# A change to a kernel

A Trainium2 kernel in Tile. Each change is traced through the code before it is run; then its result is given, and at the end why.

## The inputs

From the reference program:

~~~python
D_MODEL = 1024
BATCH = 1
SEQ = 1024
DEPTH = 1
DEC_BATCH = 8
DEC_SEQ = 8
PAST_LEN = 8192
PAGE_SIZE = 128
ATTN_HEADS = 8
ATTN_KV_HEADS = 2
GROUP = ATTN_HEADS // ATTN_KV_HEADS
HEAD_DIM = 64
ATTN_WIDTH = ATTN_HEADS * HEAD_DIM
KV_WIDTH = ATTN_KV_HEADS * HEAD_DIM
WINDOW = 128
ATTN_SCALE = HEAD_DIM ** -0.5
HGRN_HEADS = 4
HGRN_DK = 128
HGRN_DV = (D_MODEL - ATTN_WIDTH) // HGRN_HEADS
HGRN_KW = HGRN_HEADS * HGRN_DK
HGRN_VW = HGRN_HEADS * HGRN_DV
CHUNK = 64
D_MIX = ATTN_WIDTH + HGRN_VW
D_IN = ATTN_WIDTH + 2 * KV_WIDTH + 2 * HGRN_KW + 2 * HGRN_VW
D_FF = ((8 * D_MODEL // 3 + 127) // 128) * 128
ALPHA = (2.0 * DEPTH) ** 0.25
BETA = (8.0 * DEPTH) ** -0.25
LN_EPS = 1e-5
RMS_EPS = 1e-6
kernel_name = "hymba_hgrn2_swa_sink_macaron_deepnorm_step"
_first_inputs = setup_inputs
_narrow_inputs = setup_inputs
~~~

The reference program's inputs, by name, type and shape:

~~~text
x_prompt: float32 [1, 1024, 1024]
x_sample: float32 [8, 8, 1024]
state_hgrn: float32 [1, 8, 4, 128, 128]
cache_win_k: float32 [1, 8, 128, 2, 64]
cache_win_v: float32 [1, 8, 128, 2, 64]
ln1_g: float32 [1, 1024]
ln1_b: float32 [1, 1024]
ffn1_w13: float32 [1, 1024, 5632]
ffn1_w2: float32 [1, 2816, 1024]
w_in: float32 [1, 1024, 2816]
lb_param: float32 [2, 512]
attn_sink: float32 [1, 8]
attn_norm_g: float32 [1, 512]
hgrn_norm_g: float32 [1, 512]
w_out: float32 [1, 1024, 1024]
ln2_g: float32 [1, 1024]
ln2_b: float32 [1, 1024]
ffn2_w13: float32 [1, 1024, 5632]
ffn2_w2: float32 [1, 2816, 1024]
ln3_g: float32 [1, 1024]
ln3_b: float32 [1, 1024]
~~~

## The kernel

This version passes the check below. Parts that the changes do not touch are left out, as marked.

~~~python
from contextlib import ExitStack
import numpy as np
import concourse.bass as bass
import concourse.tile as tile
from concourse import mybir
F32 = mybir.dt.float32
F32R = mybir.dt.float32r
I32 = mybir.dt.int32
AF = mybir.ActivationFunctionType
ALU = mybir.AluOpType
PSUM = bass.MemoryType.PSUM
T = 1088
P = 128
KD = 8
# ... lines 15 to 20 left out
def win_perm():
    cols=[]
    for j in range(4): cols+=list(range(j*64,j*64+64))+list(range((4+j)*64,(4+j)*64+64))
    return np.array(cols+list(range(512,2816)))
# ... lines 25 to 46 left out
    d['sink']=c(np.concatenate([np.broadcast_to(sk,(128,8)),sk[(np.arange(128)//8)%8][:,None]],1))
    d['ln3']=c(np.stack([f(i['ln3_g'])[0],f(i['ln3_b'])[0]]))
    d['ident']=np.eye(128,dtype=np.float32)
    return d
VC=dict(l1g=0,l1b=8,l2g=16,l2b=24,ag=32,hg=36,lb=40)
def const_arrays():
    q=np.arange(128)[:,None]; kc=np.arange(256)[None]
    d=q+128-kc
    dd=np.where((d>=0)&(d<128),-d,-1e30).astype(np.float32)
    lm=np.zeros((128,7,64),np.float32)
    for li,m in enumerate(LEV):
        for r in range(64):
            i=r//m
            lm[2*m*i:2*m*i+m,li,r]=1
    p=np.arange(128); bb=p//64; h=(p//8)%8; t=p%8
    key=np.arange(128)
    dist=128+t[:,None]-key[None]
    sl=8*np.array(SLOPES)[h]
    sb=np.full((128,4,192),-1e30,np.float32)
    v=(dist<128)
    sb[:,:,:128]=np.where(v,-sl[:,None]*dist,-1e30)[:,None]
    for g in range(4):
        for pp in range(128):
            b=2*g+bb[pp]
            for tk in range(8):
                dd2=t[pp]-tk
                if dd2>=0: sb[pp,g,128+8*b+tk]=-sl[pp]*dd2
    l32=np.concatenate([np.tile(lm[:32,li,:16],(4,1)) for li in range(5)]+[np.tile(np.eye(32,dtype=np.float32),(4,1))],1)
    em=np.zeros((64,4),np.float32)
    em[np.arange(64),np.arange(64)//8%4]=1
    return dict(dd=dd,lm=lm.reshape(128,448),l32=l32,sb=sb.reshape(128,768),em=em)
ENGINES = {mybir.EngineType.PE, mybir.EngineType.DVE, mybir.EngineType.Activation, mybir.EngineType.Pool, mybir.EngineType.SP}
U8 = mybir.dt.uint8
LEV = (1, 2, 4, 8, 16, 32, 64)
SLOPES = [2.0 ** -(h + 1) for h in range(8)]
NHL = 8
NRAW = 7
class Clock:
    HOP = 50.0
    def __init__(s):
        s.free = dict(DVE=0.0, ACT=0.0, POOL=0.0, SP=0.0)
        s.bus = 0.0
        s.wrote = {}
        s.used = {}
        s.held = {}
        s.tags = {}
    @staticmethod
    def span(ap):
        p = ap.ap
        st = abs(p[0][0])
        if str(ap.space).endswith(bass.MemoryType.DRAM):
            return ap.offset, ap.offset + sum(abs(a) * (b - 1) for a, b in p) + 1
        o = ap.offset % st if st else ap.offset
        return o, o + sum(abs(a) * (b - 1) for a, b in p[1:]) + 1
    def there(s, ap):
        lo, hi = s.span(ap)
        return max((t for a, b, t in s.wrote.get(ap.name, ()) if a < hi and b > lo), default=0.0)
    def write(s, ap, t):
        lo, hi = s.span(ap)
        s.wrote[ap.name] = [x for x in s.wrote.get(ap.name, ()) if x[0] < lo or x[1] > hi] + [(lo, hi, t)]
        s.use(ap, t)
    def use(s, ap, t):
        s.used[ap.name] = max(s.used.get(ap.name, 0.0), t)
    def fresh(s, ap, tag, bufs):
        q = s.tags.setdefault(tag, [])
        q.append(ap.name)
        if len(q) > bufs:
            t = s.used.get(q.pop(0), 0.0)
            s.wrote[ap.name] = [(0, 1 << 30, t)]
            s.held[ap.name] = t
        return ap
    def soonest(s, tag, bufs, n=1):
        q = s.tags.get(tag, [])
        i = len(q) + n - 1 - bufs
        return s.used.get(q[i], 0.0) if 0 <= i < len(q) else 0.0
    def run(s, e, cost, outs, ins):
        t = max([s.free[e]] + [s.there(x) + s.HOP for x in ins + outs]) + cost
        s.free[e] = t
        for x in ins:
            s.use(x, t)
        for x in outs:
            s.write(x, t)
        for x in ins + outs:
            s.held[x.name] = t
    def dma(s, out, in_):
        t = max(s.free["SP"], s.there(in_) + s.HOP, s.there(out) + s.HOP) + 450.0
        s.free["SP"] = t
        n = 1
        for a, b in out.ap:
            n *= b
        s.bus = max(s.bus, t + 800.0) + n * 4 / 330.0
        s.use(in_, s.bus)
        s.write(out, s.bus + 600.0)
COST = dict(
    DVE=lambda op, n: 160.0 + 0.62 * n if op in ("tensor_scalar", "tensor_copy", "memset") else 150.0 + 1.05 * n,
    ACT=lambda op, n: 195.0 + 0.78 * n,
    POOL=lambda op, n: 100.0 + 0.85 * n if op == "memset" else 340.0 if n == 1 else 190.0 + 2.7 * n,
)
class Watch:
    def __init__(s, clock, name, engine):
        s.clock = clock
        s.name = name
        s.engine = engine
    def __getattr__(s, op):
        f = getattr(s.engine, op)
        def g(*a, **k):
            r = f(*a, **k)
            if op == "dma_start":
                s.clock.dma(a[0], a[1])
# ... lines 156 to 162 left out
            s.clock.run(s.name, cost, outs, aps)
            return r
        return g
class Engines:
    def __init__(s, clock, nc):
        s.vector = Watch(clock, "DVE", nc.vector)
        s.scalar = Watch(clock, "ACT", nc.scalar)
        s.gpsimd = Watch(clock, "POOL", nc.gpsimd)
        s.sync = Watch(clock, "SP", nc.sync)
# ... lines 172 to 179 left out
class Item:
    def __init__(self, loads, conv, frees, hl=1, rows=0, ok=None, spare=0):
        self.ok = ok
        self.spare = spare
        self.loads = loads
# ... lines 185 to 201 left out
class Ker:
    def __init__(s, tc):
        s.tc = tc
        s.clock = Clock()
        s.nc = Engines(s.clock, tc.nc)
# ... lines 207 to 210 left out
        s.live = 0
# ... lines 212 to 217 left out
        s.left = []
# ... lines 219 to 221 left out
    def pools(s, ctx):
# ... lines 223 to 225 left out
        s.wr = E(tc.tile_pool(name="wr", bufs=NRAW))
        s.wh = E(tc.tile_pool(name="wh", bufs=NHL))
        s.cst = E(tc.tile_pool(name="cst", bufs=1))
        s.tmp = E(tc.tile_pool(name="tmp", bufs=8))
        s.sm = E(tc.tile_pool(name="sm", bufs=3))
        s.mx = E(tc.tile_pool(name="mx", bufs=1))
        s.dram = E(tc.tile_pool(name="dram", bufs=1, space=bass.MemoryType.DRAM))
        s.pm = E(tc.tile_pool(name="pm", bufs=3, space=PSUM))
        s.ps = E(tc.tile_pool(name="ps", bufs=5, space=PSUM))
# ... lines 235 to 244 left out
    def pt(s, b):
        return s.clock.fresh(s.pm.tile([P, 512], F32, tag="pm", name=s.nm(b)), "pm", 3)
    def st(s, b):
        return s.clock.fresh(s.ps.tile([P, 512], F32, tag="ps", name=s.nm(b)), "ps", 5)
    def t2(s, b, w=512):
        return s.clock.fresh(s.tmp.tile([P, 576], F32, tag="t2", name=s.nm(b)), "t2", 8)[:, :w]
    def smt(s, b, w):
        return s.sm.tile([P, w], F32, tag=b, bufs=1 if w == 64 or b[:2] in ("lb", "lt") else 2 if b in ("dg", "Ts", "Tc", "hss", "hgp", "hgr", "hgt", "hr5") else 3, name=s.nm(b))
    def pe(s, out, lhsT, rhs, cost):
        c = s.clock
        t = max(s.t, c.there(lhsT) + c.HOP, c.there(rhs) + c.HOP, c.held.get(out.name, 0.0) + c.HOP)
# ... lines 256 to 272 left out
    def mm3(s, ps, pieces, xs):
        last = len(pieces) - 1
        for i, ((wh, wl), (xh, xl)) in enumerate(zip(pieces, xs)):
# ... lines 276 to 280 left out
    def add(s, gen, delay=0.0, rank=1, soft=False):
# ... lines 282 to 286 left out
    def stage(s, d):
# ... lines 288 to 291 left out
        else:
            if lat is None or isinstance(lat, float):
                d.ready = s.t + (lat or 0.0)
            else:
                d.banks = 0
                d.ready = 0.0
                for x in lat if isinstance(lat, tuple) else (lat,):
                    if isinstance(x, int):
                        d.banks = x
                    else:
                        d.ready = max(d.ready, s.clock.there(x) + 100.0)
                return
            d.banks = 0
    def due(s, d):
        return max(d.ready, s.clock.soonest("ps", 5, d.banks) if d.banks else 0.0)
    def poll(s, most=3):
        while s.stores and s.stores[0][0] <= s.t:
            s.stores.pop(0)[1]()
        for d in list(s.sides):
            if most and s.due(d) <= s.t and not (d.soft and s.clock.free["DVE"] > s.t + 800.0):
# ... lines 312 to 325 left out
        while s.stores:
            s.stores.pop(0)[1]()
    def store(s, dst, src, rows=0, delay=4200.0, then=None):
        def f():
            s.nc.sync.dma_start(dst, src)
            s.drop(rows)
            if then:
                then()
        e = (s.t + delay, f)
        s.stores.append(e)
        s.stores.sort(key=lambda x: x[0])
        return e
    def flush(s, e):
        if e in s.stores:
            s.stores.remove(e)
            e[1]()
    def room(s, n):
        while s.live + n > NROWS:
            if s.stores:
                s.stores.pop(0)[1]()
                continue
            if not s.sides:
                raise AssertionError(("rows", s.live, n))
            r = [x for x in s.sides if s.due(x) <= s.t] or [min(s.sides, key=s.due)]
            s.t = max(s.t, s.due(r[0]))
            s.stage(r[0])
    def rel(s, n):
        s.hl_soon += n
        s.hl_rel += n
    def prepare(s, units):
        s.queue = [(u, i, p) for u, (items, fn) in enumerate(units) for i, p in enumerate(items)]
        s.ready = {}
        s.nxt = s.ld = 0
        s.raw_live = 0
    def load_ahead(s, most=2):
        while most and s.ld < len(s.queue) and s.queue[s.ld][0] <= s.unit + 4:
            it = s.queue[s.ld][2]
            if s.raw_live + len(it.loads) > NRAW or (it.ok and not it.ok()):
                return
            s.load(it)
            most -= bool(it.loads)
    def load(s, it):
        while it.ok and not it.ok():
            s.stores.pop(0)[1]()
        for f in it.loads:
            f()
        s.raw_live += len(it.loads)
        s.ld += 1
    def fetch(s):
        u, i, it = s.queue[s.nxt]
        if it.hl and s.hl_live + it.hl > s.hl_cap():
            s.hl_live -= s.hl_soon
            s.hl_soon = 0
        if it.rows:
            s.room(it.rows)
        while s.ld <= s.nxt:
            s.load(s.queue[s.ld][2])
        s.hl_live += it.hl
        assert s.hl_live <= s.hl_cap(), "weight tiles"
        n = len(s.late)
        s.ready[u, i] = it.conv()
        def free():
            s.raw_live -= it.frees
        if len(s.late) > n:
            e = s.late[-1]
            f = e.pop()
            e.append(lambda: (f(), free()))
        else:
            free()
        s.nxt += 1
    def may_fetch(s, u):
        if s.nxt >= len(s.queue) or s.queue[s.nxt][0] > u:
            return False
        it = s.queue[s.nxt][2]
        return s.hl_live + it.hl <= s.hl_cap() and (not it.rows or s.live + it.rows + it.spare <= NROWS)
    def run(s, units):
        for u, (items, fn) in enumerate(units):
            s.unit = u
            s.hl_live -= s.hl_soon
            s.hl_soon = 0
            while s.nxt < len(s.queue) and s.queue[s.nxt][0] <= u:
                while s.hl_live >= s.hl_cap():
                    s.need_hl()
                if s.queue[s.nxt][1] >= 4:
                    break
                s.load_ahead()
                s.finish()
                s.fetch()
            cur = Lazy(s, u)
            h0 = s.hl_rel
            for _ in fn(cur):
                soon, s.hl_soon = s.hl_soon, 0
                s.finish()
                s.load_ahead()
                while s.may_fetch(u + 3):
                    hl = s.queue[s.nxt][2].hl
                    s.fetch()
                    if hl:
                        break
                s.hl_live -= soon
                s.poll()
            s.hl_soon += sum(it.hl for it in items) - (s.hl_rel - h0) - len(s.left)
        s.hl_live -= s.hl_soon
        s.hl_soon = 0
    def hl_cap(s):
        return NHL - max(s.as_live, s.hl_keep)
    def need_hl(s):
        assert s.sides, "weight tiles"
        r = [x for x in s.sides if s.due(x) <= s.t] or [min(s.sides, key=s.due)]
        s.t = max(s.t, s.due(r[0]))
        s.stage(r[0])
        s.hl_live -= s.hl_soon
        s.hl_soon = 0
    def raw(s):
        return s.clock.fresh(s.wr.tile([P, 4, P], F32, tag="raw", name=s.nm("raw")), "raw", NRAW)
    def hilo(s, src, nb=4, now=True):
        nc = s.nc
        hl = s.clock.fresh(s.wh.tile([P, 2, 4, P], F32R, tag="hl", name=s.nm("hl")), "hl", NHL)
        steps = [
            lambda: nc.scalar.copy(hl[:, 0, :nb], src),
            lambda: nc.vector.tensor_tensor(hl[:, 1, :nb], src, hl[:, 0, :nb].bitcast(F32), ALU.subtract),
        ]
        if now:
            steps.pop(0)()
        s.late.append(steps)
        return hl
    def finish(s, all=False):
        while s.late:
            for e in list(s.late):
                e.pop(0)()
                if not e:
                    s.late.remove(e)
            if not all:
                return
    def loader(s, box, ap, dst=None):
        def f():
            r = s.raw()
            box.append(r)
            s.nc.sync.dma_start(r if dst is None else dst(r), ap)
        return f
    def piece(s, ap, nb=4):
        box = []
        return Item([s.loader(box, ap, lambda r: r[:, :nb])], lambda: s.hilo(box.pop()[:, :nb], nb), 1)
    def split(s, hi, lo, src):
        nc = s.nc
        nc.scalar.copy(hi, src)
        nc.vector.tensor_tensor(lo, src, hi.bitcast(F32), ALU.subtract)
    def yv(s, k, c0, n):
        g = int(c0 >= 512)
        o = c0 - 512 * g
        return s.Yg[g][k // 2][:, k % 2, o : o + n]
    def y_rows(s, g):
        s.Yg[g] = [s.blk(F32, "Y", 2, 2 * GRP[g][1]) for r in range(4)]
    def src4(s, g, kp):
        q = GRP[g][1]
        a, b = s.Yg[g][kp], s.Yg[g][kp + 2]
        return a[:, :, :q], a[:, :, q:], b[:, :, :q], b[:, :, q:]
    def put(s, g, name, kp, src):
        nc = s.nc
        q = GRP[g][1]
        x = s.blk(F32R, name, 2, 2, q)
        s.X.setdefault((g, name), {})[kp] = x
        return [
            lambda: nc.scalar.copy(x[:, 0], src),
            lambda: nc.vector.tensor_tensor(x[:, 1], src, x[:, 0].bitcast(F32), ALU.subtract),
        ]
    def sums(s, g, kp):
        nc = s.nc
        q = GRP[g][1]
        b11, b12, b21, b22 = s.src4(g, kp)
        def tmp(b):
            return s.t2(b, 2 * q).rearrange("p (k n) -> p k n", k=2)
        t = [tmp(f"T{i + 1}") for i in range(4)]
        late = []
        def go():
            for e in list(late):
                e.pop(0)()
                if not e:
                    late.remove(e)
        for i, (a, b) in enumerate(((b12, b11), (b22, t[0]), (b22, b12), (b21, t[1]))):
            nc.vector.tensor_tensor(t[i], a, b, ALU.subtract)
            go()
            late.append(s.put(g, f"T{i + 1}", kp, t[i]))
            yield 1400.0
        while late:
            go()
            yield 700.0
    def direct(s, g, names, kps=(0, 1)):
        late = []
        for name in names:
            for kp in kps:
                e = s.put(g, name, kp, s.src4(g, kp)[("B11", "B12", "B21", "B22").index(name)])
                e.pop(0)()
                if late:
                    late.pop()()
                late = e
                yield 700.0
# ... lines 523 to 527 left out
    def blocks1(s):
# ... lines 529 to 534 left out
        s.Yg[1] = None
        s.blocks0 = s.add(s.sums0(), 0.0)
        yield 0.0
    def sums0(s):
# ... lines 539 to 542 left out
        s.Yg[0] = None
# ... lines 544 to 583 left out
    def start(s):
        nc = s.nc
        s.Yg = [None, None]
        s.X = {}
        s.y_rows(0)
        s.unit = 0
        def ld(q, r):
            nc.sync.dma_start(s.Yg[0][r][:, :, q * 256 : (q + 1) * 256], s.x_src(r, q * 256, 256))
        def load1():
            s.load(s.queue[s.ld][2])
        load1()
        ld(0, 0)
        ld(0, 1)
        load1()
        ld(0, 2)
        ld(0, 3)
        load1()
        load1()
        for r in range(4):
            ld(1, r)
# ... lines 604 to 612 left out
        for r in range(4):
            nc.sync.dma_start(s.Yg[1][r], s.x_src(r, 512, 576))
# ... lines 615 to 617 left out
    def rsqrt(s, v, b, w, n, mul, eps):
# ... lines 619 to 628 left out
        for _ in range(3):
            if w == 1:
                e.tensor_scalar(t, r, r, hp, ALU.mult, ALU.mult)
                e.tensor_scalar(r, t, 1.5, r, ALU.subtract, ALU.mult)
            else:
                e.tensor_tensor(t, r, r, ALU.mult)
                e.tensor_tensor(t, t, hp, ALU.mult)
                e.tensor_scalar(t, t, 1.5, None, ALU.subtract)
# ... lines 637 to 641 left out
        nat, mv, r = s.ln_stats(t0, nt)
        nb = s.smt("nb", 1)[:nt]
        s.nc.gpsimd.tensor_scalar(nb, mv[:nt, 0:1], r, -1.0, ALU.mult, ALU.mult)
        return nat, r, nb
    def ln_stats(s, t0, nt):
        nc = s.nc
        nat = [s.st("nat"), s.st("nat")]
        for k in range(KD):
            s.tr(nat[k // 4][:nt, (k % 4) * P : (k % 4 + 1) * P], s.yv(k, t0, nt), s.ident)
        st = s.sm.tile([P, 2, 6], F32, tag="st", name=s.nm("st"))
        for h in range(2):
            nc.vector.bn_stats(st[:nt, h], nat[h][:nt, :])
        mv = s.smt("mv", 2)
        nc.vector.bn_aggr(mv[:nt], st[:nt])
        r = s.rsqrt(mv[:nt, 1:2], "ln", 1, nt, 1.0, 1e-5)
        return nat, mv, r
    def ln_T(s, ci, gcol, bcol, keep):
        nc = s.nc
        c0, n = CH[ci]
        while ci and (keep, ci - 1) not in s.normed:
            yield 500.0
        parts = [(0, 256), (256, 256)] if ci == 0 else [(c0, n)]
        tiles = [(p, t0, nt) for p, (p0, pn) in enumerate(parts) for t0, nt in s.tok_tiles(p0, pn)]
        stats = []
        dg = []
        bc = {}
        def diag():
            p, t0, nt, r, nb = stats[len(dg)]
            d = s.t2("dg")
            nc.scalar.activation(d[:nt, :nt], s.ident[:nt, :nt], AF.Copy, scale=r)
            nc.scalar.activation(d[:nt, P : P + nt], s.ident[:nt, :nt], AF.Copy, scale=nb)
            dg.append(d)
        def spread(i):
            p, t0, nt = tiles[i]
            p0, pn = parts[p]
            if p not in bc:
                b = s.st("rb")
                bc[p] = (b[:, :pn], b[:, 256:512] if pn == 256 else s.st("nbp")[:, :pn])
            for ps, o in zip(bc[p], (0, P)):
                s.mm(ps[:, t0 - p0 : t0 - p0 + nt], s.ones[:nt, :], dg[i][:nt, o : o + nt], True, True)
        def apply(p):
            p0, pn = parts[p]
            rb, nbp = bc[p]
            xc = s.xc_rows(ci) if not keep and ci else None
            for q in range(6 if xc else 5):
                if q < 4:
                    for k in (2 * q, 2 * q + 1):
                        y = s.yv(k, p0, pn)
                        nc.vector.tensor_tensor(y, y, rb, ALU.mult)
                        nc.vector.tensor_tensor(y, y, nbp, ALU.add)
                if 1 <= q < 5:
                    for k in (2 * q - 2, 2 * q - 1):
                        y = s.yv(k, p0, pn)
                        nc.scalar.activation(y, y, AF.Identity, bias=s.vec[:, bcol + k : bcol + k + 1], scale=s.vec[:, gcol + k : gcol + k + 1])
                        if xc:
                            nc.scalar.copy(xc[k][0], y)
                if xc and q >= 2:
                    for k in (2 * q - 4, 2 * q - 3):
                        nc.vector.tensor_tensor(xc[k][1], s.yv(k, c0, n), xc[k][0].bitcast(F32), ALU.subtract)
                if q < (5 if xc else 4):
                    yield
            if xc:
                s.Xc[ci] = xc
            if keep and ci == 0:
                s.add(s.plain0(p), 0.0, rank=0)
        if not keep and ci:
            yield from s.wait_rows(4)
            s.live += 4
        todo = []
        i = 0
        while i < len(tiles) + 3 or todo:
            if i >= 3 and i - 3 < len(tiles):
                spread(i - 3)
                p = tiles[i - 3][0]
                if i - 3 == len(tiles) - 1 or tiles[i - 2][0] != p:
                    todo.append(apply(p))
            if todo and next(todo[0], "end") == "end":
                todo.pop(0)
            if i < len(tiles):
                p, t0, nt = tiles[i]
                nat, r, nb = s.ln_nat(t0, nt)
                stats.append((p, t0, nt, r, nb))
            if 2 <= i < len(tiles) + 2:
                diag()
            i += 1
            yield 1800.0
        s.normed.add((keep, ci))
        if not keep and ci == 0:
            while len(s.lns) < 2:
                yield 1000.0
            yield from s.wait_rows(8)
            xc = s.xc_rows(0)
            for k in range(KD + 1):
                if k < KD:
                    nc.scalar.copy(xc[k][0], s.yv(k, c0, n))
                if k:
                    nc.vector.tensor_tensor(xc[k - 1][1], s.yv(k - 1, c0, n), xc[k - 1][0].bitcast(F32), ALU.subtract)
                if k % 2:
                    yield 1300.0
            s.Xc[0] = xc
        if not keep and ci != 1:
            s.Yg[int(ci > 0)] = None
            s.drop(4)
        if keep:
            g = int(ci > 0)
            if ci != 1:
                for r in range(4):
                    s.store(s.yres[g][r], s.Yg[g][r], delay=2500.0)
            if ci == 2:
                yield 2500.0
                yield from s.blocks1()
        yield 1500.0
    def xc_rows(s, ci):
        if ci:
            s.live -= 4
            hi = [s.blk(F32R, "Xh", 4, 288) for r in range(2)]
            lo = [s.blk(F32R, "Xl", 4, 288) for r in range(2)]
            return [(hi[k // 4][:, k % 4], lo[k // 4][:, k % 4]) for k in range(KD)]
        hi = [s.blk(F32R, "Xh", 2, 512) for r in range(4)]
        lo = [s.blk(F32R, "Xl", 2, 512) for r in range(4)]
        return [(hi[k // 2][:, k % 2], lo[k // 2][:, k % 2]) for k in range(KD)]
    def plain0(s, p):
        yield from s.wait_rows(4)
        yield from s.direct(0, (("B11", "B21"), ("B12", "B22"))[p])
        s.plain.add(p)
        yield 0.0
    def ln_out(s, ci, gb, bb, yout):
        nc = s.nc
        late = []
        def second():
            t0, nt, x, r = late.pop(0)
            for h in range(2):
                sl = slice(h * 512, (h + 1) * 512)
                nc.vector.scalar_tensor_tensor(x[:nt, sl], x[:nt, sl], r, bb[:nt, sl], ALU.mult, ALU.add)
            nc.sync.dma_start(yout[t0 : t0 + nt, :], x[:nt, :1024])
            s.drop()
        for i, (t0, nt) in enumerate(s.tok_tiles(*CH[ci])):
            yield from s.wait_rows(1)
            x = s.row(F32, "xo")
            nat, mv, r = s.ln_stats(t0, nt)
            nm = s.smt("nm", 1)[:nt]
            nc.vector.tensor_scalar(nm, mv[:nt, 0:1], -1.0, None, ALU.mult)
            for h in range(2):
                sl = slice(h * 512, (h + 1) * 512)
                nc.vector.scalar_tensor_tensor(x[:nt, sl], nat[h][:nt, :], nm, gb[:nt, sl], ALU.add, ALU.mult)
            late.append((t0, nt, x, r))
            yield 3300.0
            if i:
                second()
                yield 1400.0
        if ci == 0:
            s.Yg[0] = None
            s.drop(4)
        yield 1500.0
        second()
        yield 0.0
    def ln_tail(s, ci, gb, bb, yout):
        nc = s.nc
        c0, n = CH[ci]
        tiles = [(c0, 128), (c0 + 128, 32), (c0 + 160, 128)]
        nt3 = len(tiles)
        nat = []
        st = s.sm.tile([P, nt3, 3, 6], F32, tag="st3", bufs=1, name=s.nm("st3"))
        mv = s.sm.tile([P, nt3, 2], F32, tag="mv3", bufs=1, name=s.nm("mv3"))
        nc.gpsimd.memset(mv, 1.0)
        def tr(i, h, ks):
            t0, nt = tiles[i]
            for k in ks:
                s.tr(nat[i][h][:nt, (k % 4) * P : (k % 4 + 1) * P], s.yv(k, t0, nt), s.ident)
        yield
        for i in range(nt3):
            nat.append([s.st("nat"), s.st("nat") if i else s.pt("nat")])
            tr(i, 0, range(4))
            t0, nt = tiles[i]
            nc.vector.bn_stats(st[:nt, i, 0], nat[i][0][:nt, :])
            yield
        yield
        yield
        for i in range(nt3):
            tr(i, 1, range(4, 7))
            t0, nt = tiles[i]
            nc.vector.bn_stats(st[:nt, i, 1], nat[i][1][:nt, :384])
            yield
        yield
        yield
        x = [s.row(F32, "xo") for _ in tiles]
        def last(i):
            t0, nt = tiles[i]
            tr(i, 1, range(7, 8))
            nc.vector.bn_stats(st[:nt, i, 2], nat[i][1][:nt, 384:])
            nc.vector.bn_aggr(mv[:nt, i], st[:nt, i])
        def scale(b, i, w):
            nm = s.smt(b + "m", w)
            r = s.rsqrt(mv[:, i : i + w, 1], b, w, P, 1.0, 1e-5)
            nc.vector.tensor_scalar(nm, mv[:, i : i + w, 0], -1.0, None, ALU.mult)
            return [(r[:, j : j + 1], nm[:, j : j + 1]) for j in range(w)]
        def first(i, h):
            nt, sl = tiles[i][1], slice(h * 512, (h + 1) * 512)
            nc.vector.scalar_tensor_tensor(x[i][:nt, sl], nat[i][h][:nt, :], sc[i][1][:nt], gb[:nt, sl], ALU.add, ALU.mult)
        def second(i, h):
            (t0, nt), sl = tiles[i], slice(h * 512, (h + 1) * 512)
# ... lines 843 to 867 left out
    def ffn_units(s, w13, w2, w2t, res, ln, nd, ready=None, tail=None):
# ... lines 869 to 879 left out
        def keep_g(j, g, t):
            def there():
                kept.add((j, g))
            s.store(gd[j][g], t, delay=2000.0, then=there)
        def plain(j):
            def f(hl):
                pg, pu = s.pt("pg"), s.pt("pu")
# ... lines 887 to 907 left out
        def seven_items(j):
            r = {}
            def ld(name, gu, h):
# ... lines 911 to 920 left out
            def s2():
                r["S2"] = tmp("S2")
                nc.vector.tensor_tensor(r["S2"], r["S1"], r["A11"], ALU.subtract)
                return s.hilo(r["S2"], now=False)
            def s3():
                nc.vector.tensor_tensor(r["A21"], r["A11"], r["A21"], ALU.subtract)
                return s.hilo(r["A21"], now=False)
            def a12():
                hl = s.hilo(r["A12"])
                r["late"] = s.late[-1]
                return hl
            def s4():
                while r["late"]:
                    s.finish()
                nc.vector.tensor_tensor(r["A12"], r["A12"], r["S2"], ALU.subtract)
                return s.hilo(r["A12"], now=False)
            return [
                Item([ld("A11", 0, 0)], lambda: s.hilo(r["A11"]), 0),
                Item([ld("A21", 1, 0), ld("A22", 1, 1)], s1, 0),
                Item([], s2, 0),
                Item([ld("A12", 0, 1)], a12, 0),
                Item([], s3, 2),
                Item([], lambda: s.hilo(r["A22"]), 1),
                Item([], s4, 1),
            ]
        def seven(j, groups, need=()):
            def f(hl):
                for i in need:
                    s.need(ready()[i])
                st = {g: dict(go=gout(j, g), ev=s.blk(F32, "ev", 3, GRP[g][1])) for g in groups}
                def prod(ps, hlt, g, name, first, last):
                    q = GRP[g][1]
                    x = s.xs(g, name)
                    for i in range(4):
                        wh, wl = hlt[:, 0, i], hlt[:, 1, i]
                        xh, xl = x[i]
                        s.mmr(ps[:, :q], wh, xh, first and i == 0, False, True)
                        s.mmr(ps[:, :q], wh, xl, False, False, True)
                        s.mmr(ps[:, :q], wl, xh, False, last and i == 3, True)
                def step(i, g):
                    a, b = ORDER[i]
                    d = st[g]
                    c0, q = GRP[g]
                    if i == 0:
                        d["u"] = s.st("u")
                    if i == 1:
                        d["y"] = s.pt("y")
                    if i == 3:
                        d["z"] = s.st("z") if len(groups) == 2 and g else s.pt("z")
                    ps = d["uyuzuuy"[i]]
                    prod(ps, hl[i], g, b, i in (0, 1, 3), i in (3, 5, 6))
                    u, go = d["u"][:, :q], d["go"]
                    if i == 0:
                        d["a"] = d["ev"][:, 0]
                        nc.scalar.copy(d["a"], u)
                    elif i == 2:
                        d["b"] = d["ev"][:, 1]
                        nc.scalar.copy(d["b"], u)
                    elif i == 3:
                        nc.vector.tensor_tensor(d["a"], d["z"][:, :q], d["a"], ALU.add)
                        gate(d["a"], d["a"])
                    elif i == 4:
                        d["c"] = d["ev"][:, 2]
                        nc.scalar.copy(d["c"], u)
                        nc.vector.tensor_tensor(d["c"], d["y"][:, :q], d["c"], ALU.add)
                    elif i == 5:
                        nc.vector.scalar_tensor_tensor(go[:, :q], u, 0.5, d["a"], ALU.mult, ALU.mult)
                    elif i == 6:
                        nc.vector.tensor_tensor(d["b"], d["y"][:, :q], d["b"], ALU.add)
                        gate(d["b"], d["b"])
                        nc.vector.scalar_tensor_tensor(go[:, q:], d["c"], 0.5, d["b"], ALU.mult, ALU.mult)
                        keep_g(j, g, go)
                        if j == NFF - 1:
                            for key in [k for k in s.X if k[0] == g]:
                                s.X.pop(key)
                                s.drop(2)
                def rest(i):
                    step(i, groups[0])
                    s.hl_soon += 1
                    if i == 6:
                        s.drop()
                for i in range(5 if len(groups) == 1 else 7):
                    for g in groups:
                        step(i, g)
                        if g == groups[-1]:
                            s.rel(1)
                        yield
                    if s.left:
                        s.left.pop(0)()
                        yield
                if len(groups) == 1:
                    s.left = [lambda: rest(5), lambda: rest(6)]
                else:
                    s.drop(2)
            return seven_items(j), f
        for j in range(nd):
            units.append(plain(j))
        for j in range(max(nd, NFF - 1 - nd)):
            if j < nd:
                units.append(seven(j, (1,), (0,) if j == 0 else ()))
            if nd + j < NFF - 1:
                units.append(seven(nd + j, (0, 1), (1,) if j == 0 else ()))
        units.append(seven(NFF - 1, (0, 1)))
        G = [dict(), dict(), dict()]
        per = (1, 2, 2)
        def g_item(ci, j):
            box = []
            c0, n = CH[ci]
            g = int(ci > 0)
            o = c0 - 512 * g
            def ld():
                r = s.raw().rearrange("p k c -> p (k c)")[:, :n]
                box.append(r)
                assert (j, g) in kept
                nc.sync.dma_start(r, gd[j][g][:, o : o + n])
            def conv():
                p = per[ci]
                if j % p == 0:
                    G[ci][j // p] = s.blk(F32R, "g", 2, p, n)
                x = G[ci][j // p][:, :, j % p]
                r = box.pop()
                nc.scalar.copy(x[:, 0], r)
                s.late.append([lambda: nc.vector.tensor_tensor(x[:, 1], r, x[:, 0].bitcast(F32), ALU.subtract)])
            return Item([ld], conv, 1, hl=0, rows=0 if j % per[ci] else 1, ok=lambda: (j, g) in kept, spare=3 if ci == 2 and tail else 0)
        def y_item(g):
            def conv():
                s.y_rows(g)
                for r in range(4):
                    nc.sync.dma_start(s.Yg[g][r], res(g, r))
            return Item([], conv, 0, hl=0, rows=4)
        def gx(ci, j):
            x = G[ci][j // per[ci]][:, :, j % per[ci]]
            return x[:, 0], x[:, 1]
        def done(m, ci, ps):
            c0, n = CH[ci]
            y = s.yv(m, c0, n)
# ... lines 1057 to 1062 left out
        def trio(ci, ahead):
# ... lines 1064 to 1073 left out
            def f(hl):
                ps = [s.pt("py") for m in range(3)]
# ... lines 1076 to 1088 left out
        def whole(m, cis, more=(), bank=None, steps=None, drop=None, end=None):
            items = []
            at = []
            more = list(more)
            for i, (j, nb) in enumerate(CUTS):
                at.append(len(items))
                items.append(s.piece(w2t[m, :, j : j + nb], nb))
                if more and isinstance(more[0], list):
# ... lines 1097 to 1101 left out
            def f(hl):
                last = steps() if steps else None
                for ci in cis:
                    c0, n = CH[ci]
                    parts = [(0, 160), (160, 128)] if last and m == KD - 1 else [(0, n)]
                    for o, w_ in parts:
                        ps = bank("py") if bank and ci == cis[0] else s.pt("py")
                        for i, (j0, nb) in enumerate(CUTS):
# ... lines 1110 to 1120 left out
                            if i == len(CUTS) - 1:
                                y = s.yv(m, c0 + o, w_)
# ... lines 1123 to 1128 left out
                if last and m == KD - 1:
# ... lines 1130 to 1143 left out
        for m in range(3, KD):
            more = g_items(1, 4 * (m - 5), 4 * (m - 4)) if m >= 5 else ()
            last = m == KD - 1
# ... lines 1147 to 1160 left out
    def proj_group(s, hl, ci, evac):
        c0, n = CH[ci]
        ps = s.pt("pp")
        yield from s.mm3(ps[:, :n], [(hl[h][:, 0, i], hl[h][:, 1, i]) for h in range(2) for i in range(4)], s.Xc[ci])
        evac(c0, n, ps[:, :n])
        yield
    def copy_evac(s, row):
        def e(c0, n, ps):
            s.nc.scalar.copy(row[:, c0 : c0 + n], ps)
        return e
    def nat8(s, src, dst, dsts, st):
        nc = s.nc
        for g in range(2):
# ... lines 1174 to 1177 left out
            nc.scalar.copy(dst[:, g * 512 : (g + 1) * 512], ps)
        ps = st("nat8_b_")
        s.tr(ps[:64, :P], src[:, 1024:1088], s.ident)
        nc.scalar.copy(dsts, ps[:64, :P])
    def attn_block(s, i):
# ... lines 1183 to 1191 left out
        for jp in range(2):
# ... lines 1193 to 1199 left out
            pr = s.clock.fresh(s.wh.tile([P, 2, 512], F32, tag="hl", name=s.nm("as")), "hl", NHL)
# ... lines 1201 to 1230 left out
        for q in range(5):
            if q < 4:
# ... lines 1233 to 1240 left out
                nc.scalar.copy(pb[:, : n * P], pT[:, : n * P])
# ... lines 1242 to 1262 left out
        nc.vector.tensor_tensor(o.rearrange("p (h d) -> p h d", h=8), po.rearrange("p (h d) -> p h d", h=8), rd.unsqueeze(2).to_broadcast([P, 8, 64]), ALU.mult)
# ... lines 1264 to 1288 left out
    def attn_sample(s):
# ... lines 1290 to 1297 left out
        for g in range(4):
# ... lines 1299 to 1329 left out
            nc.scalar.copy(pb[:, :P], pT[:, :P])
            nc.scalar.copy(pb[:64, P : 2 * P], pT[:64, P : 2 * P])
# ... lines 1332 to 1344 left out
            nc.scalar.copy(oo[:, :P].rearrange("p (u d) -> p u d", u=2), po[:, :64].unsqueeze(1).to_broadcast([P, 2, 64]))
# ... lines 1346 to 1350 left out
            for u in range(2):
                hs = slice(u * 64, (u + 1) * 64)
                ov = o[hs, :256].rearrange("p (f b t) -> p b f t", f=4, b=8)
                nc.scalar.copy(ov[:, 2 * g : 2 * g + 2], pT[hs, :P].rearrange("p (b f u t) -> p u b f t", b=2, f=4, u=2)[:, u])
# ... lines 1355 to 1369 left out
    def hgrn_consts(s):
# ... lines 1371 to 1377 left out
        nc.vector.tensor_tensor(e0, a, m, ALU.subtract)
        nc.scalar.activation(e0, e0, AF.Exp)
        e1 = s.smt("lb1", 4)
        nc.vector.tensor_tensor(e1, b, m, ALU.subtract)
# ... lines 1382 to 1388 left out
        s.c0 = s.cst.tile([P, 4], F32, name="c0")
# ... lines 1390 to 1396 left out
    def hgrn(s, h):
# ... lines 1398 to 1413 left out
        nc.vector.tensor_tensor(D[:, :8], ps[:, :256].rearrange("p (c t) -> p c t", c=8), s.i32.unsqueeze(1).to_broadcast([P, 8, 32]), ALU.mult)
# ... lines 1415 to 1420 left out
        for li, m in enumerate(LEV):
# ... lines 1422 to 1441 left out
            nc.vector.tensor_tensor(v(QR, tot, 1), v(QR, tot, 1), Tv[:, :, 0].unsqueeze(2).to_broadcast([P, x, m]), ALU.mult)
            nc.gpsimd.tensor_tensor(v(KL, tot, 0), v(KL, tot, 0), Tv[:, :, 1].unsqueeze(2).to_broadcast([P, x, m]), ALU.mult)
# ... lines 1444 to 1449 left out
            if m >= 32:
                for k0 in range(0, P, 2 * m):
                    nc.scalar.copy(
# ... lines 1453 to 1457 left out
            for q, r in ((P, slice(0, 8)), (64, slice(8, 9)))[: 2 if smp else 1]:
                k = r.stop - r.start
                nc.vector.copy_predicated(
                    D[:q, r].rearrange("p c (x u m) -> p c x u m", u=2, m=m)[:, :, :, 1],
                    s.l32[:q, li].rearrange("p (x m) -> p x m", m=m).unsqueeze(1).to_broadcast([q, k, 16 // m, m]),
                    ps[:q, r.start * 16 : r.stop * 16].rearrange("p (c x m) -> p c x m", c=k, m=m),
                )
            if m == 16:
                for b in range(4):
                    bs = slice(32 * b, 32 * b + 32)
                    nc.scalar.copy(A[bs, :1024].rearrange("p (c t) -> p c t", c=8)[:, :, bs], D[bs, :8])
                    if b < 2:
                        nc.scalar.copy(A[bs, 1024 + 32 * b : 1056 + 32 * b], D[bs, 8])
# ... lines 1471 to 1502 left out
        on = A
# ... lines 1504 to 1535 left out
        nc.gpsimd.tensor_tensor(Ve[:64, :512].rearrange("p (b v) -> p b v", b=4), Vs.unsqueeze(1).to_broadcast([64, 4, P]), s.em.unsqueeze(2).to_broadcast([64, 4, P]), ALU.mult)
# ... lines 1537 to 1565 left out
        def there():
            s.oh[h] = oh
        if h < 3:
            s.store(s.sp[4 + h], oh, 1, then=there)
        else:
            there()
# ... lines 1572 to 1587 left out
    def mixer_units(s, a):
# ... lines 1589 to 1606 left out
        def first(hl):
# ... lines 1608 to 1629 left out
            nc.scalar.copy(ks[:, :P], ps[:, :P])
            nc.scalar.copy(ks[:64, P : 2 * P], ps[:64, P : 2 * P])
# ... lines 1632 to 1698 left out
        def wout_a(m):
            def f(hl):
                if m % 2 == 0:
                    s.room(2)
                    for g in range(2):
                        s.Yg[g].append(s.blk(F32, "Y", 2, 2 * GRP[g][1]))
                for ci, (c0, n) in enumerate(CH):
                    ps = s.pt("py")
                    xs = [(h[:, c0 : c0 + n], l[:, c0 : c0 + n]) for h, l in s.oal]
                    yield from s.mm3(ps[:, :n], [(hl[0][:, 0, i], hl[0][:, 1, i]) for i in range(4)], xs)
                    xh, xl = (x.bitcast(F32) for x in s.Xc[ci][m])
                    y = s.yv(m, c0, n)
# ... lines 1711 to 1715 left out
                if m == KD - 1:
                    s.drop(8)
                    s.Xc = [None] * 3
            return [s.piece(w_out[0, m])], f
        units += [wout_a(m) for m in range(KD)]
        def wout_b(hl):
# ... lines 1722 to 1724 left out
            for x in list(s.sides):
# ... lines 1726 to 1729 left out
            for ci, (c0, n) in enumerate(CH):
                for m in range(KD):
                    ps = s.pt("py")
                    xs = [(h[:, c0 : c0 + n], l[:, c0 : c0 + n]) for h, l in ohl]
                    yield from s.mm3(ps[:, :n], [(hl[m][:, 0, i], hl[m][:, 1, i]) for i in range(4)], xs)
                    y = s.yv(m, c0, n)
# ... lines 1736 to 1742 left out
        units.append(([s.piece(w_out[1, m]) for m in range(KD)], wout_b))
        return units
    def wout_start(s):
        s.until(lambda: s.oal is not None)
        s.Yg = [[], []]
# ... lines 1748 to 1750 left out
    def oa_split(s):
# ... lines 1752 to 1754 left out
        for q in s.qT:
            while s.live + 2 > NROWS:
                yield 500.0
            hi = s.row(F32R, "oH")
            lo = s.row(F32R, "oL")
            for c0, n in CH:
                s.split(hi[:, c0 : c0 + n], lo[:, c0 : c0 + n], q[:, c0 : c0 + n])
                yield 200.0
            oal.append((hi, lo))
# ... lines 1764 to 1767 left out
    def oh_split(s, h):
# ... lines 1769 to 1780 left out
        hi = s.row(F32R, "oH")
        lo = s.row(F32R, "oL")
        s.ohl[h] = (hi, lo)
        for c0, n in CH:
            s.split(hi[:, c0 : c0 + n], lo[:, c0 : c0 + n], r[:, c0 : c0 + n])
# ... lines 1786 to 1788 left out
    def layer(s, a):
# ... lines 1790 to 1793 left out
        s.Xc = [None] * 3
        s.gb = s.bb = None
        def out(ci):
            if s.gb is None:
                s.gb = s.row(F32, "gb")
                s.bb = s.row(F32, "bb")
                nc.sync.dma_start(s.gb[:, :1024], a["ln3"][0:1, :].to_broadcast([P, 1024]))
                nc.sync.dma_start(s.bb[:, :1024], a["ln3"][1:2, :].to_broadcast([P, 1024]))
# ... lines 1802 to 1870 left out
~~~

## The check

Each version is built for the chip and then run in the instruction-level simulator with its race detector on. The run must end, and the outputs must be finite and agree with the reference within bounds. A version can fail by a data race, a semaphore race, a deadlock, NaN or inf, wrong values, a read of memory that it has not written, or a refusal by the build. The simulator fills memory that was never written with NaN and refuses most reads of bytes that still belong to an earlier tile. Tile gives a tile its slot at its first write; tiles of one tag take their slots in the order in which the code first writes them, while other ready work may be reordered; a deadlock over slots is found when the kernel is built.

## Change 1, to the kernel above

~~~diff
--- before.py
+++ after.py
@@ -966,7 +966,7 @@
                     if i == 1:
                         d["y"] = s.pt("y")
                     if i == 3:
-                        d["z"] = s.st("z") if len(groups) == 2 and g else s.pt("z")
+                        d["z"] = s.st("z") if g else s.pt("z")
                     ps = d["uyuzuuy"[i]]
                     prod(ps, hl[i], g, b, i in (0, 1, 3), i in (3, 5, 6))
                     u, go = d["u"][:, :q], d["go"]
@@ -1005,7 +1005,7 @@
                         if g == groups[-1]:
                             s.rel(1)
                         yield
-                    if s.left:
+                    if s.left and i in (1, 3):
                         s.left.pop(0)()
                         yield
                 if len(groups) == 1:
~~~

### Trace

1. Hunk 1: in `seven`, `step` at `i == 3`, group 1 alone now takes its `z` bank from tag "ps" (5 banks) instead of "pm" (3 banks). The two-group case is unaltered: `z` of group 0 stays in "pm", `z` of group 1 in "ps".
 Hunk 2: the two deferred closures in `s.left` (`rest(5)`, `rest(6)`) are now run after i=1 and i=3 of the next unit, formerly after i=0 and i=1. This touches the lives of the old `u` and `y` banks, two "hl" tiles, the `ev` row and the `go` tile.

2. Hunk 1, operand check. `st` and `pt` both make `[P, 512]` F32 PSUM tiles. Group 1 uses q columns; `xc_rows` and the x loads give group 1 576 columns in all, so q=288, within one 2 KiB bank. `prod(..., i in (0, 1, 3), i in (3, 5, 6))` opens and closes `z` in the same step, and `nc.vector.tensor_tensor(d["a"], d["z"][:, :q], d["a"], ALU.add)` has one PSUM input. The Trainium skill's PSUM page allows VectorE at most one tensor input from PSUM; this obeys it.

3. "ps" load. A single unit holds `u` and, at i=3, `z`: two of five. In the following pair, old `u` lives until `rest(5)` after i=1, beside `u0` and `u1`: three of five. `z1` comes at i=3, after `rest(5)` was written, so again three. A side needing two `nat` banks still fits. This closes.

4. Are both closures always consumed? A pair runs `range(7)`, a single `range(5)`; both contain 1 and 3. Two singles in a row also work: the old pair is popped before `s.left = [lambda: rest(5), lambda: rest(6)]` is set again. Nothing is lost or run twice. In that case "pm" holds old `y` and new `y`, with `z` in "ps".

5. "pm" load in a pair after a single. Old `y` was started at the single's i=1, and its last matmuls and read are in `rest(6)`. New i=1 first-writes `y0`, `y1`: all three banks are live. At new i=3, group 0 executes `s.pt("z")`, a fourth tile, and `rest(6)` is written only after both groups of i=3. Formerly `rest(6)` preceded it. Does `z0` wait on old `y` for ever?

6. Follow the cycle. `z0` needs a "pm" slot; `y0` and `y1` are needed through i=6, so old `y` must go. Its release needs `rest(6)`: twelve matmuls into old `y`, then `d["b"] = y + d["b"]`. The matmuls read old `hl[6]` and `s.xs(1, ...)`, both converted earlier: the queue is fetched in order, so old item 6 precedes new items 0 to 3. Old `d["b"]` was copied at the old i=2. Neither instruction first-writes a new "pm" tile, and old `y` already has its slot. `gate`, which may take temporaries, comes after the read that frees old `y`. No edge leads from these instructions back to `z0`.

7. So the code order is unfortunate, but tag order binds only first writes; as far as tag order goes, other ready work may go ahead of the blocked `z0` matmul, on PE and VectorE alike. `rest(6)` is ready, frees the slot, and `z0` follows. The bodies of `mmr` and `pe` are left out, so an extra ordering edge there cannot be excluded; the printed part of `pe` only keeps the clock estimate.

8. Does running old-`y` matmuls amid other groups harm accumulation? Per the Trainium skill's PSUM page, `first_mm` clears bits in its own bank and quadrants. Live tiles occupy different banks, and `rest(6)` starts nothing: `i in (0, 1, 3)` is false. Values stand.

9. "hl" accounting. Old tiles 5 and 6 stay live longer; `s.hl_soon += 1` still happens in `rest` after its reads are written. `may_fetch` keeps `hl_live` within `hl_cap()`. With two old tiles held, six of eight remain for new items 0 to 3, and each finished step does `s.rel(1)`. The state at a single's end is made by its own five steps, and `- len(s.left)` still subtracts two. The `fetch` assertion is not provoked.

10. Rows. The pair's `go` and `ev` are allocated before its first step in both versions, so peak demand there is unchanged. `s.drop()` and `keep_g` come two steps later; seven-item weights have `rows=0`, and `g_item` loads wait on `(j, g) in kept`. NROWS is left out, but no new row is taken in the delay.

11. Weighing: the riskiest new access is `z0`'s first write with three "pm" tiles live. It is closed by `rest(6)`'s `nc.vector.tensor_tensor(d["b"], d["y"][:, :q], d["b"], ALU.add)`, which depends on nothing blocked. Deadlock remains the chief alternative if unseen lines pin PE order. The forecast is a pass, perhaps with a lost overlap.

Verdict before the run: it passes the check (chance of passing: 69 in 100).

### Result

The version deadlocked.

~~~text
DeadlockException: Deadlock detected!
Tile raw181_1227 (needed by I-1228, InstDMACopy from kernel.py::153) is waiting for a slot of tag 'raw' of pool 'wr' (bufs=7); all of that tag's slots are held by raw139_914, raw146_953, raw147_955, raw164_1054, raw165_1056, raw170_1091, raw171_1093.
Tile z175_1142 (needed by I-1143, InstMatmult from kernel.py::269) is waiting for a slot of tag 'pm' of pool 'pm' (bufs=3); all of that tag's slots are held by y145_938, y167_1060, y169_1076.
If the tiles on a line above must be live at the same time, raise bufs= for their tag or give some of them another tag.
  line 1856, in kernel: with tile.TileContext(nc) as tc:
~~~

## Trying a fix

Step 5 found it: `y145_938` is the single's `y`, `y167_1060` and `y169_1076` the pair's, and `z175_1142` the fourth "pm" tile before `rest(6)`. Step 7's reordering did not rescue it. `raw181_1227` is likely a consequence. `rest(6)` must come after i=2; hunk 1 and `rest(5)` stay.

~~~diff
--- before.py
+++ after.py
@@ -1006,5 +1006,5 @@
                             s.rel(1)
                         yield
-                    if s.left and i in (1, 3):
+                    if s.left and i in (1, 2):
                         s.left.pop(0)()
                         yield
~~~

With `rest(6)` written before i=3, the old `y` ends before `z0` needs its slot, so "pm" holds at most three tiles. The single's `z` stays in "ps" and both closures still run in every unit. The old `u` still lives one step longer than in the passing kernel, and a side that holds several "ps" banks could meet it; the old `hl` tiles also stay longer. These counts appear to fit, so a pass is likely. Chance of passing: 85 in 100.

The patched version passed the check.

The run confirms that finishing the old `y` before i=3 cures the fault for the check; the patched version was not run on a chip. Hunk 1 passed only together with this patch. What is given up is one step of the delay of `rest(6)`. Two phrases are too strong: "must come after i=2", since the passing kernel runs it after i=1, and "in every unit", since `if s.left` needs a preceding single-group unit.

## Why change 1 failed

The message reports a tile that waits while all slots of its tag are held. On an engine whose order `tc.manual_schedule` fixes, work that frees a slot but stands in code order behind the demand for a further tile on that engine cannot run first, and here it did not. Before the change, `if s.left:` ran `rest(5)` after i=0 and `rest(6)` after i=1, which finished the old `y` before the pair asked for `z0`. Why `rest(6)` did not pass the blocked work is not named by the message.

On a chip. The build stops while the instructions are being ordered, so no program exists and nothing reaches a chip.

The trace in hindsight. Step 5 had the place and the count. Step 7 dismissed it: "`rest(6)` is ready, frees the slot, and `z0` follows." It took "other ready work may be reordered" to mean that later matmuls and their VectorE read would pass a blocked one, which does not hold on engines whose order `tc.manual_schedule` fixes. Step 11 repeated this as "depends on nothing blocked". Step 6 showed only that no data edge was visible.



The message does not implicate hunk 1: the tile waiting is group 0's `z`, still in "pm", and no "ps" tile is listed. The patched version keeps that hunk and passes.

To carry over. When a change delays the work that releases a tile, count that tag's live tiles in code order up to each new first write. If the release is written after a demand beyond `bufs` on an engine whose order `tc.manual_schedule` fixes, do not expect it to run first.
